# A change to a kernel

A Trainium2 kernel in raw Bass for eight cores. Each change is traced through the code before it is run; then its result is given, and at the end why.

## The inputs

From the reference program:

~~~python
D_MODEL = 1024
BATCH = 8
SEQ = 2048
DEPTH = 1
CTX_LEN = 256
GRID_W = 64
CHUNK = 64
EPS = 1e-6
RET_HEADS = 4
RET_DK = 256
RET_DV = 512
RET_QK = RET_HEADS * RET_DK
RET_V = RET_HEADS * RET_DV
ROPE_THETA = 10000.0
ROPE_FREQS = RET_DK // 4
SSD_INNER = 2 * D_MODEL
SSD_HEADDIM = 64
SSD_HEADS = SSD_INNER // SSD_HEADDIM
SSD_GROUPS = 8
SSD_HPG = SSD_HEADS // SSD_GROUPS
SSD_STATE = 128
SSD_BC = SSD_GROUPS * SSD_STATE
SSD_CONV_W = 5
SSD_CONV_DIM = SSD_INNER + 2 * SSD_BC
SSD_NORM_GROUP = SSD_INNER // SSD_GROUPS
N_BRANCH = 2
IN_SIZES = (RET_QK, RET_QK, RET_V, RET_V, SSD_INNER, SSD_CONV_DIM, 2 * SSD_HEADS, N_BRANCH * D_MODEL)
IN_OFFSETS = tuple(int(o) for o in np.cumsum(IN_SIZES)[:-1])
IN_DIM = int(sum(IN_SIZES))
def setup_inputs(seed: int = 0) -> dict:
    key = jax.random.key(seed)
    ks = jax.random.split(key, 20)
    nrm = lambda k, shape, scale: jax.random.normal(k, shape, jnp.float32) * scale
    x = nrm(ks[0], (BATCH, SEQ, D_MODEL), 1.0)
    c = nrm(ks[1], (BATCH, D_MODEL), 1.0)
    ctx = nrm(ks[2], (BATCH, CTX_LEN, D_MODEL), 1.0)
    c_ctx = nrm(ks[3], (D_MODEL,), 1.0)
    w_mod = nrm(ks[4], (DEPTH, D_MODEL, 3 * D_MODEL), 0.5 * D_MODEL ** -0.5)
    b_mod = nrm(ks[5], (DEPTH, 3 * D_MODEL), 0.02)
    norm_pre_w = 1.0 + nrm(ks[6], (DEPTH, D_MODEL), 0.02)
    norm_post_w = 1.0 + nrm(ks[7], (DEPTH, D_MODEL), 0.02)
    w_in = nrm(ks[8], (DEPTH, D_MODEL, IN_DIM), D_MODEL ** -0.5)
    gamma0 = 1.0 - 2.0 ** (-5.0 - np.arange(RET_HEADS))
    ret_decay = (jnp.asarray(np.log(gamma0 / (1.0 - gamma0)), jnp.float32)[None, None, :]
                 + nrm(ks[9], (DEPTH, 2, RET_HEADS), 0.1))
    ret_gn_w = 1.0 + nrm(ks[10], (DEPTH, RET_V), 0.02)
    ssd_conv_w = nrm(ks[11], (DEPTH, SSD_CONV_W, SSD_CONV_DIM), SSD_CONV_W ** -0.5)
    ssd_conv_b = nrm(ks[12], (DEPTH, SSD_CONV_DIM), 0.02)
    dt0 = jnp.exp(jax.random.uniform(ks[13], (DEPTH, 2, SSD_HEADS), jnp.float32,
                                     float(np.log(1e-3)), float(np.log(1e-1))))
    ssd_dt_bias = dt0 + jnp.log(-jnp.expm1(-dt0))
    ssd_a_log = jnp.log(jax.random.uniform(ks[14], (DEPTH, 2, SSD_HEADS), jnp.float32, 1.0, 16.0))
    ssd_D = 1.0 + nrm(ks[15], (DEPTH, SSD_HEADS), 0.1)
    ssd_norm_w = 1.0 + nrm(ks[16], (DEPTH, SSD_INNER), 0.02)
    w_ret_o = nrm(ks[17], (DEPTH, RET_V, D_MODEL), RET_V ** -0.5)
    w_ssd_o = nrm(ks[18], (DEPTH, SSD_INNER, D_MODEL), SSD_INNER ** -0.5)
    w_out = nrm(ks[19], (DEPTH, D_MODEL, D_MODEL), D_MODEL ** -0.5)
    return {'x': x, 'c': c, 'ctx': ctx, 'c_ctx': c_ctx, 'w_mod': w_mod, 'b_mod': b_mod,
            'norm_pre_w': norm_pre_w, 'norm_post_w': norm_post_w, 'w_in': w_in,
            'ret_decay': ret_decay, 'ret_gn_w': ret_gn_w, 'ssd_conv_w': ssd_conv_w,
            'ssd_conv_b': ssd_conv_b, 'ssd_dt_bias': ssd_dt_bias, 'ssd_a_log': ssd_a_log,
            'ssd_D': ssd_D, 'ssd_norm_w': ssd_norm_w, 'w_ret_o': w_ret_o, 'w_ssd_o': w_ssd_o,
            'w_out': w_out}
~~~

## The kernel

This version passes the check below. Parts that the changes do not touch are left out, as marked.

~~~python
import numpy as np
import ml_dtypes
from contextlib import ExitStack
import concourse.bass as bass
import concourse.mybir as mybir
from concourse.bass_utils import run_bass_kernel_spmd
F32 = mybir.dt.float32
BF16 = mybir.dt.bfloat16
AF = mybir.ActivationFunctionType
ALU = mybir.AluOpType
EPS = 1e-6
NTOK = 2304
# ... lines 13 to 18 left out
class Counts:
# ... lines 20 to 33 left out
    def step(self, name, *key):
        s, b = self.base(name)
        self.n[b] += 1
        self.seen[(name,) + key] = (name, self.n[b])
        return s, 1
# ... lines 39 to 43 left out
    def at(self, name, *key):
        return self.sem(name), self.table.get((name,) + key, (name, 1))[1]
    def slot(self, name, slot, *key):
        s, b = self.base(name + str(slot))
        self.n[b] += 16
        self.seen[(name,) + key] = (name + str(slot), self.n[b])
        return s, 16
# ... lines 51 to 53 left out
def emit_program(table):
# ... lines 55 to 82 left out
    w_in_v = w_in_d.rearrange("(kc p) n -> p kc n", p=128)
# ... lines 84 to 86 left out
    with ExitStack() as st:
        ct = Counts(nc, st, table)
        uid = [0]
        def sb(name, shape, dt, stack=st):
            uid[0] += 1
            return stack.enter_context(nc.sbuf_tensor("s%d_%s" % (uid[0], name), list(shape), dt))
        ps_all = st.enter_context(nc.psum_tensor("ps_all", [128, 4096], F32))
        def bank(i, n=1):
            return ps_all[:, i * 512:(i + n) * 512]
# ... lines 96 to 112 left out
        bwd_tiles = [1, 0] + list(range(17, 2, -1))
# ... lines 114 to 228 left out
        def stage_r(ph):
# ... lines 230 to 257 left out
            units = [("kc", 0)] + [("k", 0, b, t) for b in range(4) for t in range(2)] + [("v", 0, t) for t in range(18)]
# ... lines 259 to 290 left out
            def on_pe():
# ... lines 292 to 345 left out
                def back_state(h, s):
# ... lines 347 to 357 left out
                def fwd_state(h, c):
                    if c < 0:
                        pe.wait_ge(*ct.at("sbu", h, 6))
                    else:
                        pe.wait_ge(*ct.at("sfu", h, c - 1))
                    state(h, "sfm", c, c, [Kf[:, 2 * c + 2 + kt, :] for kt in range(2)], 2)
# ... lines 364 to 537 left out
            def on_dve():
# ... lines 539 to 565 left out
                def fwd_update(h, c):
                    dve.wait_ge(*ct.at("sfm", h, c))
                    if c < 0:
                        dve.wait_ge(*ct.at("Sb", h, 7))
                        dve.tensor_copy(out=S32[:], in_=bank(2, 2)).then_inc(*ct.step("sfu", h, c))
                    else:
                        dve.wait_ge(*ct.at("Sf", h, c))
                        dve.scalar_tensor_tensor(out=S32[:], in0=S32[:], scalar=g256[:, h:h + 1], in1=bank(2, 2), op0=ALU.mult, op1=ALU.add).then_inc(*ct.step("sfu", h, c))
# ... lines 574 to 641 left out
            def on_pool():
                def weights(h, u):
                    if h > 0:
                        pool.wait_ge(*ct.at("rproj", (("k", h - 1, 3, 1), ("q", h - 1, 3, 1), ("v", h - 1, 17), ("g", h - 1, 15))[u]))
                    c0 = (1024 + h * 256, h * 256, 2048 + h * 512, 4096 + h * 512)[u]
                    pool.dma_start(out=wR[u][:], in_=w_in_v[:, :, c0:c0 + (256 if u < 2 else 512)]).then_inc(*ct.slot("wr", u, h, u))
# ... lines 648 to 698 left out
        def stage_p(ph):
            wdt = sb("wdt", [128, 8, 64], BF16, ph)
            ssdc = sb("ssdc", [128, NC_SSD], F32, ph)
            identf = sb("identfP", [128, 128], F32, ph)
# ... lines 703 to 793 left out
            def on_dve():
# ... lines 795 to 802 left out
                dve.scalar_tensor_tensor(out=dt[:].rearrange(flat), in0=xd[:].rearrange(flat), scalar=0.0, in1=ee[:].rearrange(flat),
                                         op0=ALU.max, op1=ALU.add).then_inc(*ct.step("dts", 0))
                dve.wait_ge(*ct.at("dts", 0))
                dve.tensor_tensor(out=aa[:], in0=dt[:], in1=Aneg[:].unsqueeze(1).broadcast_to([128, 18, 64]), op=ALU.mult).then_inc(*ct.step("aa", 0))
                dve.tensor_scalar(out=lnd[:].rearrange(flat), in0=dt[:].rearrange(flat), scalar1=1e-37, scalar2=None, op0=ALU.max).then_inc(*ct.step("lnd", 0))
                for d in range(2):
                    dve.wait_ge(*ct.at("wrx", d, 1))
                    dve.tensor_tensor(out=wall[:, d, :, :], in0=wr[:, d, :, :], in1=dt[:, :, d * 32:(d + 1) * 32], op=ALU.mult)
# ... lines 811 to 813 left out
                for s in range(17):
                    dve.tensor_copy(out=ET[:, s, 1, :], in_=et[:, 1, bwd_tiles[s], :])
                for q in range(4):
                    dve.wait_ge(*ct.at("lnT", q))
                    dve.wait_ge(*ct.at("ATc", q))
                    dve.tensor_tensor(out=YT[:, q * 512:(q + 1) * 512], in0=bank(obank[q])[0:64, :], in1=AT[:, q * 512:(q + 1) * 512], op=ALU.subtract).then_inc(*ct.step("YTs", q))
                for s in (1, 2):
# ... lines 821 to 823 left out
                    dve.tensor_tensor(out=rA[:], in0=(AT if s == 1 else rA)[:], in1=spA[s - 1][:], op=ALU.subtract).then_inc(*ct.step("res", "A", s))
                    dve.wait_ge(*ct.at("spl", "Y", s - 1))
                    if s == 2:
                        dve.wait_ge(*ct.at("res", "Y", 1))
# ... lines 828 to 833 stand in the diff
            on_act()
            on_dve()
            on_pool()
        def stage_s(ph):
            XB = [sb("XB%d" % i, [128, 18, 384], BF16, ph) for i in range(2)]
            BT = [sb("BT%d" % i, [128, 2308], BF16, ph) for i in range(2)]
            CT = sb("CT", [128, 2308], BF16, ph)
            xsT = [sb("xsT%d" % i, [128, 2308], BF16, ph) for i in range(2)]
            raw = [sb("raw%d" % i, [128, 2312], F32, ph) for i in range(2)]
# ... lines 843 to 849 stand in the diff
            xwb = [sb("xwb%d" % i, [128, 256], BF16, ph) for i in range(4)]
            xwf = [sb("xwf%d" % i, [128, 256], BF16, ph) for i in range(2)]
            EL = sb("EL", [47, 2, 512], BF16, ph)
            ER = sb("ER", [47, 2, 4, 512], BF16, ph)
            gi = [sb("gi%d" % i, [128, 2, 256], BF16, ph) for i in range(2)]
            Dec = [sb("Dec%d" % i, [128, 2, 512], F32, ph) for i in range(2)]
            Ms = [sb("Ms%d" % i, [128, 2, 4, 128], BF16, ph) for i in range(2)]
            szT = sb("szT", [128, 2, NLAT], BF16, ph)
            e2 = [sb("e2_%d" % i, [128, 2, 256], F32, ph) for i in range(2)]
# ... lines 859 to 870 stand in the diff
            def chan(g, k):
                return (16 + g, g * 2, g * 2 + 1, 24 + g)[k]
            def slot_units(g, c):
# ... lines 874 to 878 left out
                    out = [("p", g, k, b) for b in ((0, 1), (2,), (3,), (4,))[j]]
                elif k == 3:
# ... lines 881 to 905 stand in the diff
            def ubank(u):
# ... lines 907 to 912 stand in the diff
                return bank(2 + (c // 2) % 2).rearrange("p (q t) -> p q t", q=2)[:, :, (c % 2) * 128:(c % 2) * 128 + 128]
            def on_sp():
                def quad(m):
# ... lines 916 to 918 left out
                    for d in range(2):
                        r0 = d * 32 + g * 4
                        sp.dma_start(out=ER[32 * d:32 * d + 3, m % 2, :, :], in_=XA_d[:, r0:r0 + 4, q * 512:(q + 1) * 512]).then_inc(*ct.slot("erow", m % 2, m, "x", d))
                        for s in range(3):
                            sp.dma_start(out=EL[32 * d + 3 + 4 * s:32 * d + 7 + 4 * s, m % 2, :], in_=YA_d[s, r0:r0 + 4, q * 512:(q + 1) * 512]).then_inc(*ct.slot("erow", m % 2, m, s, d))
                def y_store(g, p):
                    n = g * 8 + p
                    sp.wait_ge(*ct.at("fin", g, p))
                    sp.dma_start(out=ysT_d[g * 256:(g + 1) * 256, p * 256:(p + 1) * 256].rearrange("(fc p) t -> p fc t", p=128), in_=ysT[n % 2][:]).then_inc(*ct.slot("ysd", n % 2, n))
                sp.dma_start(out=negm[:].rearrange("p a b -> p (a b)"), in_=negm_d[:, :]).then_inc(*ct.dma("sconst", 0))
                sp.dma_start(out=identf[:], in_=identf_d[:, :]).then_inc(*ct.dma("sconst", 1))
# ... lines 930 to 934 left out
                for n in range(128):
# ... lines 936 to 945 stand in the diff
            def on_pe():
                def begin(u):
                    i = unit_no[u]
                    if i >= 2:
                        pe.wait_ge(*ct.at(*freed(units[i - 2])))
                    return ubank(u)
                def project(u):
                    ps = begin(u)
                    g, k, b = u[1:]
                    t0, w, r0 = nblocks(k)[b]
                    if b == 0:
                        pe.wait_ge(*ct.landed("ws", g, k))
                    for kc in range(8):
                        ins = pe.matmul(ps[:, 0:w], lhsT=wx[k % 2][:, kc, :], rhs=hT[:, kc, t0:t0 + w], start=(kc == 0), stop=(kc == 7))
                    ins.then_inc(*ct.step("sproj", u))
                def z_unit(u):
                    ps = begin(u)
                    g, blk, fc = u[1:]
                    if blk == 0 and fc == 0:
                        pe.wait_ge(*ct.landed("ws", g, 4))
                    for kc in range(8):
                        ins = pe.matmul(ps, lhsT=wz[:, kc, fc * 128:(fc + 1) * 128], rhs=hT[:, kc, 256 + blk * 512:768 + blk * 512], start=(kc == 0), stop=(kc == 7))
                    ins.then_inc(*ct.step("sproj", u))
                def exponents(g, c):
                    m = g * 4 + c // 4
# ... lines 971 to 978 stand in the diff
                        o = (c % 4) * 128
                        pe.matmul(bank(d).rearrange("p (r i) -> p r i", r=4), lhsT=EL[32 * d:32 * d + 15, m % 2, o:o + 128], rhs=ER[32 * d:32 * d + 15, m % 2, :, o:o + 128],
                                  start=False, stop=True).then_inc(*ct.step("E", g, c, d))
# ... lines 982 to 999 stand in the diff
                    u0 = ytok(2 + c)
                    pe.matmul(bank(5)[:, 0:256], lhsT=CT[:, u0:u0 + 128], rhs=Sf_st[c % 2][:], start=True, stop=True)
                    pe.matmul(bank(5)[:, 256:512], lhsT=CT[:, u0:u0 + 128], rhs=Sb_st[:, c, :], start=True, stop=True).then_inc(*ct.step("inter", g, c))
                def squares(g, p):
                    u = ("ssq", g, p)
                    ps = begin(u)
                    pe.wait_ge(*ct.at("sq", g, p))
                    for q in range(2):
                        ins = pe.matmul(ps[:, 0:256], lhsT=onesb[:], rhs=sqb[p % 2][:, q, :], start=(q == 0), stop=(q == 1))
                    ins.then_inc(*ct.step("ssq", g, p))
                def outputs(g, c):
                    yb = ybank(c)
                    p = c // 2
                    if c % 2 == 0:
                        if p >= 2:
                            pe.wait_ge(*ct.at("zm", g, p - 2))
                        elif g > 0:
                            pe.wait_ge(*ct.at("zm", g - 1, 6 + p))
                    if c == 0:
                        pe.wait_ge(*ct.at("dD", g))
                    pe.wait_ge(*ct.at("Ms", g, c))
                    pe.wait_ge(*ct.at("gi", g, c))
                    for q in range(2):
                        for d in range(2):
                            pe.matmul(yb[:, q, :], lhsT=gi[c % 2][:, d, q * 128:(q + 1) * 128], rhs=identb[:], start=(q == 0 and d == 0), stop=False, skip_group_check=True)
                    for r in range(4):
                        o = yb[64 * (r % 2):64 * (r % 2) + 64, r // 2, :]
                        x = XB[g % 2][:, 2 + c, r * 64:(r + 1) * 64]
                        pe.matmul(o, lhsT=x, rhs=dD[:, 0, r, :], start=False, stop=False, skip_group_check=True)
                        pe.matmul(o, lhsT=x, rhs=dD[:, 1, r, :], start=False, stop=False, skip_group_check=True)
                        pe.matmul(o, lhsT=x, rhs=Ms[c % 2][:, 0, r, :], start=False, stop=False, skip_group_check=True)
                        ins = pe.matmul(o, lhsT=x, rhs=Ms[c % 2][:, 1, r, :], start=False, stop=True, skip_group_check=True)
                    ins.then_inc(*ct.step("ymm", g, c))
                def transposes(u):
                    ps = begin(u).bitcast(BF16)
                    g, f, j = u[1:]
                    if j == 0:
                        pe.wait_ge(*ct.at("conv", g, f))
# ... lines 1038 to 1041 left out
                    ins.then_inc(*ct.step("xtr_s", u))
                def back_state(g, s):
# ... lines 1044 to 1052 stand in the diff
                    pe.wait_ge(*ct.at("xwf", g, t))
                    pe.matmul(ps[:, 0:256], lhsT=XB[g % 2][:, t, 256:384], rhs=xwf[t % 2][:], start=True, stop=True).then_inc(*ct.step("fmm", g, t))
                for b in range(5):
                    project(("p", 0, 0, b))
                for G in range(-1, 8):
                    for c in range(16):
                        if G >= 0:
                            if c < 14:
# ... lines 1061 to 1100 stand in the diff
                    if c >= 2:
                        act.wait_ge(*ct.at("Ms", g, c - 2))
                    elif g > 0:
                        act.wait_ge(*ct.at("Ms", g - 1, 14 + c))
                    for d in range(2):
                        act.wait_ge(*ct.at("E", g, c, d))
                        act.activation(out=Dec[c % 2][:, d, :], in_=bank(d), func=AF.Exp).then_inc(*ct.step("Dec", g, c, d))
                def raw_copy(u):
                    g, k, b = u[1:]
                    t0, w, r0 = nblocks(k)[b]
                    if b == 0:
                        if k >= 2:
                            act.wait_ge(*ct.at("tap", g, k - 2, 4))
                        elif g > 0:
                            act.wait_ge(*ct.at("tap", g - 1, k + 2, 4))
                        elif k < 2:
                            act.wait_ge(*ct.at("pad", 0))
                    act.wait_ge(*ct.at("sproj", u))
                    act.activation(out=raw[k % 2][:, r0:r0 + w], in_=ubank(u)[:, 0:w], func=AF.Copy).then_inc(*ct.step("raw", *u[1:]))
                def conv(g, k):
                    act.wait_ge(*ct.at("tap", g, k, 4))
                    bias = vecs[:, V_CONVB + chan(g, k):V_CONVB + chan(g, k) + 1]
                    if k == 3 and g > 0:
                        act.wait_ge(*ct.at("sc", g - 1, 15))
                        act.wait_ge(*ct.at("inter", g - 1, 15))
                    if k == 3:
                        act.activation(out=CT[:, 260:2308], in_=acc[:, 260:2308], func=AF.Silu, bias=bias).then_inc(*ct.step("conv", g, k))
                    else:
                        dst = (BT[g % 2], xsT[0], xsT[1])[k]
                        act.activation(out=dst[:], in_=acc[:], func=AF.Silu, bias=bias).then_inc(*ct.step("conv", g, k))
                def z_silu(u):
                    g, blk, fc = u[1:]
                    act.wait_ge(*ct.at("sproj", u))
                    if g > 0:
                        act.wait_ge(*ct.at("zm", g - 1, 2 * blk + 1))
                    act.activation(out=szT[:, fc, blk * 512:(blk + 1) * 512], in_=ubank(u), func=AF.Silu).then_inc(*ct.step("sz", *u[1:]))
                def square(g, p):
                    act.wait_ge(*ct.at("zm", g, p))
                    if p >= 2:
                        act.wait_ge(*ct.at("ssq", g, p - 2))
                    elif g > 0:
                        act.wait_ge(*ct.at("ssq", g - 1, 6 + p))
                    act.activation(out=sqb[p % 2][:], in_=e2[p % 2][:], func=AF.Square).then_inc(*ct.step("sq", g, p))
                def root(g, p):
                    act.wait_ge(*ct.at("ssq", g, p))
                    if p >= 2:
                        act.wait_ge(*ct.at("fin", g, p - 2))
                    elif g > 0:
                        act.wait_ge(*ct.at("fin", g - 1, 6 + p))
                    act.activation(out=rb[p % 2][:], in_=ubank(("ssq", g, p))[:, 0:256], func=AF.Ln, scale=1.0 / 256.0, bias=epsc[:, 0:1]).then_inc(*ct.step("rbl", g, p))
                    act.wait_ge(*ct.at("rbl", g, p))
                    act.activation(out=rb[p % 2][:], in_=rb[p % 2][:], func=AF.Exp, scale=-0.5).then_inc(*ct.step("rb", g, p))
                def xb_copy(u):
                    g, f, j = u[1:]
                    act.wait_ge(*ct.at("xtr_s", u))
                    act.activation(out=XB[g % 2][:, j * 6:j * 6 + 6, (256, 0, 128)[f]:(256, 0, 128)[f] + 128],
# ... lines 1157 to 1163 stand in the diff
                        act.wait_ge(*ct.at("inter", g, c - 2))
                    elif g > 0:
                        act.wait_ge(*ct.at("inter", g - 1, 14 + c))
                    act.activation(out=Sf_st[c % 2][:], in_=Sf32[(c + 1) % 2][:], func=AF.Copy).then_inc(*ct.step("Sfc", g, c))
# ... lines 1168 to 1170 left out
                for G in range(-1, 8):
                    for c in range(16):
# ... lines 1173 to 1213 stand in the diff
                    u = 0 if k < 3 else 260
                    if kk == 0:
                        dve.wait_ge(*ct.at("raw", g, k, len(nblocks(k)) - 1))
                        if k > 0:
                            dve.wait_ge(*ct.at("conv", g, k - 1))
                        elif g > 0:
                            dve.wait_ge(*ct.at("conv", g - 1, 3))
                        dve.tensor_scalar(out=acc[:, u:2308], in0=raw[k % 2][:, u:2308], scalar1=wk, scalar2=None, op0=ALU.mult).then_inc(*ct.step("tap", g, k, 0))
                    else:
                        dve.wait_ge(*ct.at("tap", g, k, kk - 1))
                        dve.scalar_tensor_tensor(out=acc[:, u:2308], in0=raw[k % 2][:, u + kk:2308 + kk], scalar=wk, in1=acc[:, u:2308],
                                                 op0=ALU.mult, op1=ALU.add).then_inc(*ct.step("tap", g, k, kk))
                def masked(g, c):
                    dve.wait_ge(*ct.at("sc", g, c))
                    dve.wait_ge(*ct.at("Dec", g, c, 1))
                    if c >= 2:
                        dve.wait_ge(*ct.at("ymm", g, c - 2))
                    elif g > 0:
                        dve.wait_ge(*ct.at("ymm", g - 1, 14 + c))
                    dve.tensor_tensor(out=Ms[c % 2][:].rearrange("p d r i -> p (d r) i"), in0=bank(4)[:, 0:128].unsqueeze(1).broadcast_to([128, 8, 128]),
                                      in1=Dec[c % 2][:].rearrange("p d (r i) -> p (d r) i", r=4), op=ALU.mult).then_inc(*ct.step("Ms", g, c))
                def scaled_inter(g, c):
# ... lines 1236 to 1240 left out
                    dve.tensor_tensor(out=gi[c % 2][:].rearrange("p d (r q) -> p d r q", q=64), in0=bank(5).rearrange("p (d r q) -> p d r q", d=2, r=4),
                                      in1=ecs[:, c, :, g * 4:(g + 1) * 4].unsqueeze(3).broadcast_to([128, 2, 4, 64]), op=ALU.mult).then_inc(*ct.step("gi", g, c))
                def gated(g, p):
                    dve.wait_ge(*ct.at("ymm", g, 2 * p + 1))
                    dve.wait_ge(*ct.at("sz", g, p // 2, 1))
                    if p >= 2:
                        dve.wait_ge(*ct.at("sq", g, p - 2))
                        dve.wait_ge(*ct.at("fin", g, p - 2))
                    elif g > 0:
                        dve.wait_ge(*ct.at("sq", g - 1, 6 + p))
                        dve.wait_ge(*ct.at("fin", g - 1, 6 + p))
                    dve.tensor_tensor(out=e2[p % 2][:], in0=bank(2 + p % 2).rearrange("p (q t) -> p q t", q=2), in1=szT[:, :, p * 256:(p + 1) * 256], op=ALU.mult).then_inc(*ct.step("zm", g, p))
                def finish(g, p):
                    n = g * 8 + p
                    dve.wait_ge(*ct.at("rb", g, p))
                    if n >= 2:
                        dve.wait_ge(*ct.landed("ysd", n - 2))
                    dve.tensor_tensor(out=ysT[n % 2][:], in0=e2[p % 2][:], in1=rb[p % 2][:].unsqueeze(1).broadcast_to([128, 2, 256]), op=ALU.mult).then_inc(*ct.step("fin", g, p))
                def heads(tile):
                    return tile[:].rearrange("p (r q) -> p r q", q=64)
                def decay(g, s, d):
                    return ET[:, s, d, g * 4:(g + 1) * 4].unsqueeze(2).broadcast_to([128, 4, 64])
                def back_update(g, s):
                    if s == 0:
# ... lines 1265 to 1279 stand in the diff
                        dve.wait_ge(*ct.at("fmm", g, 0))
                        if g > 0:
# ... lines 1282 to 1285 left out
                    dve.tensor_tensor(out=heads(Tf32), in0=heads(Sf32[(t - 1) % 2]), in1=decay(g, t, 0), op=ALU.mult).then_inc(*ct.step("fmul", g, t))
# ... lines 1287 to 1290 left out
                    dve.tensor_tensor(out=Sf32[t % 2][:], in0=Tf32[:], in1=ps, op=ALU.add).then_inc(*ct.step("fadd", g, t))
                for G in range(-1, 8):
                    for c in range(16):
                        k, j = c // 4, c % 4
                        if G < 7 and j == 3:
                            tap(G + 1, k, 4)
                        if G >= 0:
# ... lines 1298 to 1320 stand in the diff
            def on_pool():
# ... lines 1322 to 1328 stand in the diff
                    elif g > 0 and k < 2:
                        pool.wait_ge(*ct.at("sproj", ("p", g - 1, k + 2, len(nblocks(k + 2)) - 1)))
                    c0 = 8192 + chan(g, k) * 128 if k < 4 else 6144 + g * 256
                    pool.dma_start(out=(wx[k % 2] if k < 4 else wz)[:], in_=w_in_v[:, :, c0:c0 + (128 if k < 4 else 256)]).then_inc(*ct.slot("ws", k % 2 if k < 4 else 2, g, k))
                def skip_weights(g):
                    if g > 0:
# ... lines 1335 to 1350 stand in the diff
                def back_x(g, s):
                    if s >= 4:
                        pool.wait_ge(*ct.at("bmm", g, s - 4))
                    if s == 0:
                        pool.wait_ge(*ct.at("xbev", g, 2, 2))
                    weighted(g, xwb[s % 4], bwd_tiles[s], 1).then_inc(*ct.step("xwb", g, s))
                def fwd_x(g, t):
# ... lines 1358 to 1365 stand in the diff
                for rv in raw:
                    for (p0, p1) in ((0, 2), (258, 262), (2310, 2312)):
                        ins = pool.memset(rv[:, p0:p1], 0.0)
# ... lines 1369 to 1390 stand in the diff
            on_dve()
            on_pool()
        def stage_o(ph):
# ... lines 1394 to 1408 left out
            def on_sp():
                def y_load(br, tb):
                    if br == 1:
                        sp.wait_ge(*ct.at("oo", unit(3, tb, 1)))
                    sp.dma_start(out=yB[:, tb, :, :], in_=(yrT_d if br == 0 else ysT_d)[:, tb * 512:(tb + 1) * 512].rearrange("(kc p) t -> p kc t", p=128)).then_inc(*ct.slot("yb", tb, br, tb))
# ... lines 1414 to 1475 left out
            def on_act():
                def weights(n, q):
                    i = n * 8 + q
                    act.wait_ge(*ct.landed("wst", i))
                    if q == 0 and n >= 2:
                        act.wait_ge(*ct.at("oo", unit(n - 2, 3, 1)))
                    fac = V_GNW if n < 4 else V_SNW
                    for j in range(2):
                        kc = q * 2 + j
                        ins = act.activation(out=wo[n % 2][:, kc, :], in_=wst[i % 2][:, j, :], func=AF.Identity,
                                             scale=vecs[:, fac + kc:fac + kc + 1])
                    ins.then_inc(*ct.step("wcast", i))
# ... lines 1488 to 1539 left out
            def on_pool():
# ... lines 1541 to 1547 left out
                for n in range(8):
                    if n >= 4:
                        for tb in range(4):
                            for f in range(2):
# ... lines 1552 to 1554 left out
                                pool.tensor_tensor(out=mdst, in0=mdst, in1=tm[u % 2][:], op=ALU.add).then_inc(*ct.step("madd", u))
                    if n + 2 < 8:
                        gate_weights(n + 2)
                    if n == 1:
                        pool.dma_start(out=wf[:], in_=w_out_d.rearrange("(kc p) n -> p kc n", p=128)).then_inc(*ct.slot("wfl", 0, 0))
                for t in range(16):
                    pool.wait_ge(*ct.landed("xf", t // 4 * 4 + 3))
                    pool.wait_ge(*ct.at("scl", t))
                    pool.tensor_tensor(out=oF[t % 4][:], in0=oF[t % 4][:], in1=xF[t], op=ALU.add).then_inc(*ct.step("res", t))
# ... lines 1564 to 1568 left out
        for label, stage in enumerate((stage_h, stage_r, stage_p, stage_s, stage_o)):
            with ExitStack() as ph:
                stage(ph)
            if stage is stage_r:
                early.close()
# ... lines 1574 to 1579 stand in the diff
            join(label)
        return nc, ct.seen
# ... lines 1582 to 1584 left out
def host_constants():
# ... lines 1586 to 1611 left out
    return dict(identb=identb, erc=erc, ropet=ropet, dlt=dlt, io=io, ko=ko, ssdc=ssdc, negm=negm,
                identf=np.eye(128, dtype=np.float32))
# ... lines 1614 to 1649 left out
~~~

## The check

Each version is built for the chip and then run in the instruction-level simulator with its race detector on. The run must end, and the outputs must be finite and agree with the reference within bounds. A version can fail by a data race, a semaphore race, a deadlock, NaN or inf, wrong values, a read of memory that it has not written, or a refusal by the build. The simulator fills memory that was never written with NaN and refuses most reads of bytes that still belong to an earlier tile.

## Change 1, to the kernel above

~~~diff
--- before.py
+++ after.py
@@ -828,6 +828,9 @@
                     dve.tensor_tensor(out=rY[:], in0=(YT if s == 1 else rY)[:], in1=spY[s - 1][:], op=ALU.subtract).then_inc(*ct.step("res", "Y", s))
             def on_pool():
                 pool.dma_start(out=wdt[:], in_=w_in_v[:, :, 12288:12352]).then_inc(*ct.slot("wdt", 0, 0))
+                pool.dma_start(out=wx[0][:], in_=w_in_v[:, :, 8192 + 16 * 128:8192 + 17 * 128]).then_inc(*ct.slot("ws", 0, 0, 0))
+                pool.dma_start(out=wx[1][:], in_=w_in_v[:, :, 8192:8320]).then_inc(*ct.slot("ws", 1, 0, 1))
+                pool.dma_start(out=wz[:], in_=w_in_v[:, :, 6144:6400]).then_inc(*ct.slot("ws", 2, 0, 4))
                 pool.wait_ge(*ct.at("xyst", "Y", 2))
             on_sp()
             on_pe()
@@ -843,7 +846,7 @@
             acc = sb("acc", [128, 2308], F32, ph)
             Sb_st = sb("Sb_st", [128, 16, 256], BF16, ph)
             Sf_st = [sb("Sf_st%d" % i, [128, 256], BF16, ph) for i in range(2)]
-            Sb32 = [sb("Sb32_%d" % i, [128, 256], F32, ph) for i in range(2)]
+            Sb32 = [sb("Sb32_%d" % i, [128, 256], F32, ph) for i in range(4)]
             Sf32 = [sb("Sf32_%d" % i, [128, 256], F32, ph) for i in range(2)]
             Tb32 = sb("Tb32", [128, 256], F32, ph)
             Tf32 = sb("Tf32", [128, 256], F32, ph)
@@ -859,12 +862,11 @@
             sqb = [sb("sqb%d" % i, [128, 2, 256], BF16, ph) for i in range(2)]
             rb = [sb("rb%d" % i, [128, 256], F32, ph) for i in range(2)]
             ysT = [sb("ysT%d" % i, [128, 2, 256], BF16, ph) for i in range(2)]
-            wz = sb("wzS", [128, 8, 256], BF16, ph)
-            wx = [sb("wxS%d" % i, [128, 8, 128], BF16, ph) for i in range(2)]
             negm = sb("negm", [128, 2, 512], BF16, ph)
             identf = sb("identf", [128, 128], F32, ph)
             onesb = sb("onesb", [128, 128], BF16, ph)
             dD = sb("dD", [128, 2, 4, 128], BF16, ph)
+            dDt = sb("dDt", [128, 4, 128], F32, ph)
             epsc = sb("epsc", [128, 1], F32, ph)
             def nblocks(k):
                 return ([] if k == 3 else [(0, 256, 2)]) + [(256 + q * 512, 512, 262 + q * 512) for q in range(4)]
@@ -881,25 +883,25 @@
                     out = [("p", g, k, j)]
                 if c >= 4 and c % 4 < 3:
                     out.append(("t", g, c // 4 - 1, c % 4))
-                if c in (7, 11, 15):
-                    out += [("z", g, (c - 7) // 4, 0), ("z", g, (c - 7) // 4, 1)]
+                if c % 4 == 3:
+                    out += [("z", g, c // 4, 0), ("z", g, c // 4, 1)]
                 return out
             units = [("p", 0, 0, b) for b in range(5)]
             for G in range(-1, 8):
                 for c in range(16):
-                    if G >= 0 and c < 14:
-                        units.append(("fs", G, c + 3))
-                    if G >= 0 and c >= 2 and c % 2 == 0:
-                        units.append(("ssq", G, c // 2 - 1))
+                    if G >= 0 and c < 13:
+                        units.append(("fs", G, c + 4))
+                    if G >= 0 and c >= 3 and c % 2 == 1:
+                        units.append(("ssq", G, (c - 3) // 2))
                     units += slot_units(G + 1, c)
-                if G < 7:
-                    units += [("z", G + 1, 3, 0), ("z", G + 1, 3, 1)]
-                if G >= 0:
+                if G == 7:
                     units.append(("ssq", G, 7))
-                if G < 7:
+                else:
                     for s in range(17):
-                        if s in (2, 4, 6):
+                        if s in (2, 4, 6, 8):
                             units.append(("fs", G + 1, s // 2 - 1))
+                        if s == 6 and G >= 0:
+                            units.append(("ssq", G, 7))
                         if s in (6, 8, 10, 12, 14) and G < 6:
                             units.append(("p", G + 2, 0, (s - 6) // 2))
             unit_no = {u: i for i, u in enumerate(units)}
@@ -907,6 +909,8 @@
                 return bank(6 + unit_no[u] % 2)
             def freed(u):
                 return ({"p": "raw", "z": "sz", "ssq": "rbl", "t": "xbev", "fs": "fadd"}[u[0]],) + u[1:]
+            def bbank(s):
+                return bank(5 - s % 2)
             def ytok(u0):
                 return u0 * 128 if u0 < 2 else 260 + (u0 - 2) * 128
             def ybank(c):
@@ -936,10 +940,11 @@
                     g, c = n // 16, n % 16
                     if c % 4 == 3 and n // 4 + 2 < 32:
                         quad(n // 4 + 2)
-                    if c >= 2 and c % 2 == 0:
-                        y_store(g, c // 2 - 1)
-                    if c == 0 and g > 0:
-                        y_store(g - 1, 7)
+                    if c >= 4 and c % 2 == 0:
+                        y_store(g, c // 2 - 2)
+                    if c < 2 and g > 0:
+                        y_store(g - 1, 6 + c)
+                y_store(7, 6)
                 y_store(7, 7)
                 for n in (62, 63):
                     sp.wait_ge(*ct.landed("ysd", n))
@@ -971,8 +976,8 @@
                     for d in range(2):
                         if c > 0:
                             pe.wait_ge(*ct.at("Dec", g, c - 1, d))
-                        else:
-                            pe.wait_ge(*ct.at("badd", g, 16 - d))
+                        elif g > 0:
+                            pe.wait_ge(*ct.at("Dec", g - 1, 15, d))
                         if c % 4 == 0 and d == 0:
                             pe.wait_ge(*ct.landed("erow", m, 2, 1))
                         pe.matmul(bank(d), lhsT=identb[:], rhs=negm[:, d, :], start=True, stop=False)
@@ -982,18 +987,16 @@
                 def scores(g, c):
                     if c >= 1:
                         pe.wait_ge(*ct.at("Ms", g, c - 1))
-                    elif g > 0:
-                        pe.wait_ge(*ct.at("Ms", g - 1, 15))
-                    if c == 0:
+                    else:
+                        pe.wait_ge(*ct.at("badd", g, 15))
                         pe.wait_ge(*ct.at("conv", g, 3))
                     u0 = ytok(2 + c)
                     pe.matmul(bank(4)[:, 0:128], lhsT=BT[g % 2][:, u0:u0 + 128], rhs=CT[:, u0:u0 + 128], start=True, stop=True).then_inc(*ct.step("sc", g, c))
                 def inter(g, c):
                     if c >= 1:
                         pe.wait_ge(*ct.at("gi", g, c - 1))
-                    elif g > 0:
-                        pe.wait_ge(*ct.at("gi", g - 1, 15))
-                    if c == 0:
+                    else:
+                        pe.wait_ge(*ct.at("badd", g, 16))
                         pe.wait_ge(*ct.at("conv", g, 3))
                         pe.wait_ge(*ct.at("Scopy", g, 16))
                     pe.wait_ge(*ct.at("Sfc", g, c))
@@ -1044,9 +1047,9 @@
                     if s >= 2:
                         pe.wait_ge(*ct.at("badd", g, s - 2))
                     elif g > 0:
-                        pe.wait_ge(*ct.at("Dec", g - 1, 15, s))
+                        pe.wait_ge(*ct.at("gi" if s == 0 else "Ms", g - 1, 15))
                     pe.wait_ge(*ct.at("xwb", g, s))
-                    pe.matmul(bank(s % 2)[:, 0:256], lhsT=XB[g % 2][:, bwd_tiles[s], 256:384], rhs=xwb[s % 4][:], start=True, stop=True).then_inc(*ct.step("bmm", g, s))
+                    pe.matmul(bbank(s)[:, 0:256], lhsT=XB[g % 2][:, bwd_tiles[s], 256:384], rhs=xwb[s % 4][:], start=True, stop=True).then_inc(*ct.step("bmm", g, s))
                 def fwd_state(g, t):
                     u = ("fs", g, t)
                     ps = begin(u)
@@ -1061,40 +1064,41 @@
                                 exponents(G, c + 2)
                             if c < 15:
                                 inter(G, c + 1)
-                            if c < 14:
-                                fwd_state(G, c + 3)
-                            if c >= 2 and c % 2 == 0:
-                                squares(G, c // 2 - 1)
                             outputs(G, c)
-                        for u in slot_units(G + 1, c):
+                            if c < 13:
+                                fwd_state(G, c + 4)
+                            if c >= 3 and c % 2 == 1:
+                                squares(G, (c - 3) // 2)
+                        new = slot_units(G + 1, c)
+                        for u in new:
                             if u[0] == "p":
                                 project(u)
                             elif u[0] == "t":
                                 transposes(u)
-                            else:
-                                z_unit(u)
                         if G >= 0 and c < 14:
                             scores(G, c + 2)
-                    if G < 7:
-                        z_unit(("z", G + 1, 3, 0))
-                        z_unit(("z", G + 1, 3, 1))
-                    if G >= 0:
-                        squares(G, 7)
+                        for u in new:
+                            if u[0] == "z":
+                                z_unit(u)
                     if G == 7:
+                        squares(7, 7)
                         break
                     g = G + 1
-                    for s in range(17):
-                        back_state(g, s)
-                        if s in (2, 4, 6):
-                            fwd_state(g, s // 2 - 1)
-                        if s in (6, 8, 10, 12, 14) and g < 7:
-                            project(("p", g + 1, 0, (s - 6) // 2))
                     if g == 0:
                         pe.wait_ge(*ct.at("sconst", 2))
                     exponents(g, 0)
+                    for s in range(17):
+                        back_state(g, s)
+                        if s in (2, 4, 6, 8):
+                            fwd_state(g, s // 2 - 1)
+                        if s == 6 and G >= 0:
+                            squares(G, 7)
+                        if s in (6, 8, 10, 12, 14) and g < 7:
+                            project(("p", g + 1, 0, (s - 6) // 2))
+                        if s == 10:
+                            exponents(g, 1)
                     scores(g, 0)
                     inter(g, 0)
-                    exponents(g, 1)
                     scores(g, 1)
             def on_act():
                 def decays(g, c):
@@ -1157,7 +1161,7 @@
                                    in_=ubank(u).bitcast(BF16)[:, 0:768].rearrange("p (a b) -> p a b", b=128), func=AF.Copy).then_inc(*ct.step("xbev", *u[1:]))
                 def back_copy(g, s):
                     act.wait_ge(*ct.at("badd", g, s))
-                    act.activation(out=Sb_st[:, 16 - s, :], in_=Sb32[s % 2][:], func=AF.Copy).then_inc(*ct.step("Scopy", g, s))
+                    act.activation(out=Sb_st[:, 16 - s, :], in_=Sb32[s % 4][:], func=AF.Copy).then_inc(*ct.step("Scopy", g, s))
                 def fwd_copy(g, c):
                     act.wait_ge(*ct.at("fadd", g, c + 1))
                     if c >= 2:
@@ -1173,41 +1177,39 @@
                         if G >= 0:
                             if c < 14:
                                 decays(G, c + 2)
+                            if c >= 3 and c % 2 == 1:
+                                root(G, (c - 3) // 2)
+                            if c < 14:
+                                fwd_copy(G, c + 2)
                             if c >= 2 and c % 2 == 0:
-                                root(G, c // 2 - 1)
-                        new = slot_units(G + 1, c)
-                        for u in new:
+                                square(G, c // 2 - 1)
+                        if c % 4 == 3 and G < 7:
+                            conv(G + 1, c // 4)
+                        for u in slot_units(G + 1, c):
                             if u[0] == "p":
                                 raw_copy(u)
                             elif u[0] == "t":
                                 xb_copy(u)
-                        if G >= 0 and c < 14:
-                            fwd_copy(G, c + 2)
-                        if G >= 0 and c % 2 == 1:
-                            square(G, c // 2)
-                        if c in (3, 7, 11) and G < 7:
-                            conv(G + 1, c // 4)
-                        for u in new:
-                            if u[0] == "z" and c < 15:
+                            else:
                                 z_silu(u)
+                    if G >= 0:
+                        square(G, 7)
                     if G == 7:
                         root(7, 7)
                         break
                     g = G + 1
-                    conv(g, 3)
-                    for blk in (2, 3):
-                        for fc in range(2):
-                            z_silu(("z", g, blk, fc))
-                    if G >= 0:
-                        root(G, 7)
                     for s in range(1, 17):
                         back_copy(g, s)
+                        if s == 4:
+                            decays(g, 0)
                         if s in (5, 7):
                             fwd_copy(g, (s - 5) // 2)
                         if s in (6, 8, 10, 12, 14) and g < 7:
                             raw_copy(("p", g + 1, 0, (s - 6) // 2))
-                    decays(g, 0)
-                    decays(g, 1)
+                        if s == 8 and G >= 0:
+                            root(G, 7)
+                        if s == 11:
+                            decays(g, 1)
             def on_dve():
                 def tap(g, k, kk):
                     wk = vecs[:, V_CONVW + kk * 32 + chan(g, k):V_CONVW + kk * 32 + chan(g, k) + 1]
@@ -1265,15 +1267,15 @@
                         dve.wait_ge(*ct.at("bmm", g, 0))
                         if g > 0:
                             dve.wait_ge(*ct.at("Scopy", g - 1, 16))
-                        dve.tensor_copy(out=Sb32[0][:], in_=bank(0)[:, 0:256]).then_inc(*ct.step("badd", g, 0))
+                        dve.tensor_copy(out=Sb32[0][:], in_=bbank(0)[:, 0:256]).then_inc(*ct.step("badd", g, 0))
                         return
                     dve.wait_ge(*ct.at("badd", g, s - 1))
-                    dve.tensor_tensor(out=heads(Tb32), in0=heads(Sb32[(s - 1) % 2]), in1=decay(g, s, 1), op=ALU.mult).then_inc(*ct.step("bmul", g, s))
-                    if s >= 3:
-                        dve.wait_ge(*ct.at("Scopy", g, s - 2))
+                    dve.tensor_tensor(out=heads(Tb32), in0=heads(Sb32[(s - 1) % 4]), in1=decay(g, s, 1), op=ALU.mult).then_inc(*ct.step("bmul", g, s))
+                    if s >= 5:
+                        dve.wait_ge(*ct.at("Scopy", g, s - 4))
                     dve.wait_ge(*ct.at("bmul", g, s))
                     dve.wait_ge(*ct.at("bmm", g, s))
-                    dve.tensor_tensor(out=Sb32[s % 2][:], in0=Tb32[:], in1=bank(s % 2)[:, 0:256], op=ALU.add).then_inc(*ct.step("badd", g, s))
+                    dve.tensor_tensor(out=Sb32[s % 4][:], in0=Tb32[:], in1=bbank(s)[:, 0:256], op=ALU.add).then_inc(*ct.step("badd", g, s))
                 def fwd_update(g, t):
                     ps = ubank(("fs", g, t))[:, 0:256]
                     if t == 0:
@@ -1298,23 +1300,27 @@
                             if c < 15:
                                 masked(G, c + 1)
                                 scaled_inter(G, c + 1)
-                            if c < 14:
-                                fwd_update(G, c + 3)
-                            if c >= 2 and c % 2 == 0:
-                                finish(G, c // 2 - 1)
+                            if c >= 4 and c % 2 == 0:
+                                finish(G, c // 2 - 2)
                             if c % 2 == 1:
                                 gated(G, c // 2)
                         if G < 7 and j < 3:
                             if j == 0:
                                 tap(G + 1, k, 0)
                             tap(G + 1, k, j + 1)
-                    if G >= 0:
-                        finish(G, 7)
+                        if G >= 0 and c < 13:
+                            fwd_update(G, c + 4)
                     if G == 7:
+                        finish(7, 6)
+                        finish(7, 7)
                         break
                     for s in range(17):
                         back_update(G + 1, s)
-                        if s in (2, 4, 6):
+                        if s == 1 and G >= 0:
+                            finish(G, 6)
+                        if s == 10 and G >= 0:
+                            finish(G, 7)
+                        if s in (2, 4, 6, 8):
                             fwd_update(G + 1, s // 2 - 1)
                     masked(G + 1, 0)
                     scaled_inter(G + 1, 0)
@@ -1322,7 +1328,7 @@
                 def weights(g, k):
                     if g > 7:
                         return
-                    if k == 4 and g > 0:
+                    if k == 4:
                         pool.wait_ge(*ct.at("sproj", ("z", g - 1, 3, 1)))
                     elif k in (2, 3):
                         pool.wait_ge(*ct.at("sproj", ("p", g, k - 2, len(nblocks(k - 2)) - 1)))
@@ -1335,16 +1341,12 @@
                         pool.wait_ge(*ct.at("ymm", g - 1, 15))
                     else:
                         pool.wait_ge(*ct.at("sconst", 2))
-                    if g > 0:
-                        pool.wait_ge(*ct.at("fin", g - 1, 6))
-                        pool.wait_ge(*ct.at("sq", g - 1, 6))
-                    dDt = e2[0][:].rearrange("p d (r i) -> p (d r) i", i=128)
-                    pool.tensor_tensor(out=dDt, in0=identf[:].unsqueeze(1).broadcast_to([128, 4, 128]),
+                    pool.tensor_tensor(out=dDt[:], in0=identf[:].unsqueeze(1).broadcast_to([128, 4, 128]),
                                        in1=rowss[:, R_D - RS + g * 4:R_D - RS + g * 4 + 4].unsqueeze(2).broadcast_to([128, 4, 128]), op=ALU.mult).then_inc(*ct.step("dDx", g, 0))
                     pool.wait_ge(*ct.at("dDx", g, 0))
-                    pool.tensor_copy(out=dD[:, 0, :, :], in_=dDt).then_inc(*ct.step("dDx", g, 1))
+                    pool.tensor_copy(out=dD[:, 0, :, :], in_=dDt[:]).then_inc(*ct.step("dDx", g, 1))
                     pool.wait_ge(*ct.at("dDx", g, 1))
-                    pool.tensor_tensor(out=dD[:, 1, :, :], in0=dDt, in1=dD[:, 0, :, :], op=ALU.subtract).then_inc(*ct.step("dD", g))
+                    pool.tensor_tensor(out=dD[:, 1, :, :], in0=dDt[:], in1=dD[:, 0, :, :], op=ALU.subtract).then_inc(*ct.step("dD", g))
                 def weighted(g, out, t, d):
                     return pool.tensor_tensor(out=out[:].rearrange("p (r q) -> p r q", q=64), in0=XB[g % 2][:, t, 0:256].rearrange("p (r q) -> p r q", q=64),
                                               in1=wall[:, d, t, g * 4:(g + 1) * 4].unsqueeze(2).broadcast_to([128, 4, 64]), op=ALU.mult)
@@ -1358,8 +1360,6 @@
                     if t >= 2:
                         pool.wait_ge(*ct.at("fmm", g, t - 2))
                     weighted(g, xwf[t % 2], t, 0).then_inc(*ct.step("xwf", g, t))
-                for k in (0, 1, 4):
-                    weights(0, k)
                 pool.memset(EL[:], 1.0).then_inc(*ct.step("el1", 0))
                 pool.memset(onesb[:], 1.0)
                 pool.memset(epsc[:], EPS).then_inc(*ct.step("epsc", 0))
@@ -1369,22 +1369,22 @@
                 ins.then_inc(*ct.step("pad", 0))
                 for G in range(-1, 8):
                     for c in range(16):
-                        if G >= 0 and c < 14:
-                            fwd_x(G, c + 3)
+                        if G >= 0 and c < 13:
+                            fwd_x(G, c + 4)
                         if c in (0, 4) and G < 7:
                             weights(G + 1, 2 + c // 4)
                         if c in (8, 12):
                             weights(G + 2, c // 4 - 2)
-                        if c == 2 and G >= 0:
-                            weights(G + 1, 4)
                     if G == 7:
                         break
                     for s in range(17):
                         back_x(G + 1, s)
-                        if s in (2, 4, 6):
+                        if s in (2, 4, 6, 8):
                             fwd_x(G + 1, s // 2 - 1)
                         if s == 3:
                             skip_weights(G + 1)
+                        if s == 12:
+                            weights(G + 2, 4)
             on_sp()
             on_pe()
             on_act()
@@ -1574,6 +1574,8 @@
                 mid = ExitStack()
                 ET = sb("ET", [128, 17, 2, 32], F32, mid)
                 wall = sb("wall", [128, 2, 18, 32], F32, mid)
+                wz = sb("wzS", [128, 8, 256], BF16, mid)
+                wx = [sb("wxS%d" % i, [128, 8, 128], BF16, mid) for i in range(2)]
                 ecs = sb("ecs", [128, 16, 2, 32], F32, mid)
             if stage is stage_s:
                 mid.close()
~~~

### Trace

1. The diff in order, no judgement yet:
- stage_p `on_pool`: three weight DMAs into `wx[0]`, `wx[1]`, `wz`, semaphores ws0, ws1, ws2.
- `Sb32` goes from 2 to 4 tiles. `wz`/`wx` move to `mid`. New `dDt`, 2 KiB.
- `slot_units`: z at every c%4==3. `units` reordered: fs at c+4, ssq at odd c, a fourth fs at s=8, ssq 7 at s=6.
- `bbank(s)` gives bank 5 (even s) or 4 (odd s) instead of banks 0/1.
- SP: y_store two chunks later.
- PE: waits of `exponents`, `scores`, `inter`, `back_state`; new order of the main and backward loops.
- ACT: new order of root, fwd_copy, square, conv, z_silu; decays and root(G,7) inside the s loop.
- DVE: `Sb32[s % 4]`, finish and fwd_update moved.
- Pool: `dDt`, initial weights removed, `weights(G+2, 4)` at s=12.

2. Are the moved weights written before their first read? `project(("p",0,0,0))` waits on `ct.landed("ws", 0, 0)`, and the new DMA records key (0,0) through `ct.slot("ws", 0, 0, 0)`. Likewise (0,1) and (0,4). The sources agree: chan(0,0)=16 gives 8192+2048, chan(0,1)=0 gives 8192, and z gives 6144. `mid` is filled when `stage is stage_r` ends, before stage_p, and closes after stage_s. What `join` does to semaphores is left out, so persistence across it cannot be settled here.

3. Space in stage_s, in bytes per partition. XB 27648, BT 9232, CT 4616, xsT 9232, raw 18496, acc 9232 and Sb_st 8192 make 86648. Sf_st 1024, Sb32 4096, Sf32 2048, Tb32+Tf32 2048, xwb 2048, xwf 1024, EL 2048, ER 8192, gi 2048, Dec 8192, Ms 4096, szT 8192, e2 4096, sqb 2048, rb 2048 and ysT 2048 bring 141944. negm, identf, onesb, dD and dDt add 6912: 148856. mid has 4352+4608+4096+8192=21248, and a bf16 hT over 8x2304 would be 36864: about 206968. The Trainium skill's SBUF page puts usable space near 208 KiB, 212992. The small vectors are left out, so the total is not exact; nothing printed exceeds the limit.

4. Can banks 4 and 5 collide between the backward pass and its neighbours? back_state(g,0) writes bank 5 after `gi` (g-1,15), its last reader. s=1 writes bank 4 after `Ms` (g-1,15). Later s waits badd(s-2), the same bank. `scores(g,0)` waits badd 15 (bank 4) and `inter(g,0)` badd 16 (bank 5). Exponents keep banks 0/1 and wait for Dec(g-1,15,d). Closed.

5. Sb32 with four tiles: badd s overwrites the tile of s-4, and the DVE waits Scopy(s-4) for s>=5. Tile 0 at s=4 held s=0, which has no Scopy; its reader is bmul(1), and badd(1) waited on it. At a new group s=0 waits Scopy(g-1,16), and ACT completion there covers earlier copies in its FIFO. Closed.

6. Main loop, G=0, c=5. PE: exponents(7) needs Dec(6), from ACT c=4. inter(6) needs Sfc(6), from ACT c=4. fwd_state(9) needs raw(1,2,1) and squares(1) needs sq(1), both from ACT c=4. ACT c=5: root(1), whose ssq is PE c=5; fwd_copy(7) needs fadd(8), DVE c=4. DVE c=5: masked(6), then gated(2), which needs sq(0) and fin(0), at ACT c=2 and DVE c=4. No cycle. At c=15, root(6) meets squares(6), and z(G+1,3,*) follows conv(G+1,3), whose tap 4 the DVE issues at the head of c=15. Closed.

7. SP: quad(4) is issued at (0,11), after y_store(0,3) at c=10, whose fin is DVE c=10. The early `exponents(1,0)` therefore has its rows on the way. y_store(0,6) and (0,7) run at n=16 and 17, with fins at DVE s=1 and s=10. Coverage p=0..5, then 6, 7; closed.

8. `dDt`: written and read only by Pool, with waits dDx 0 and dDx 1. The next group first waits ymm(g-1,15), which follows the dD wait. The old waits on e2[0] go with the old alias. `weights(G+2,4)` waits sproj of z(G+1,3,1), issued at c=15. Closed.

9. Backward pass, g=0 (G=-1): no ssq entry. The units are z(0,3,0), z(0,3,1), fs0, fs1, fs2, p(1,0,0), fs3, p(1,0,1), and so on. fs3 waits on the unit two before it, fs2, freed by fadd 2 on the DVE at s=6. ACT at s=8 runs raw_copy(p(1,0,1)), whose matmuls follow fs3. It proceeds.

10. Backward pass, g=1 (G=0). The list built for s=6 is fs(1,2), ssq(0,7), p(2,0,0); for s=8 it is fs(1,3), p(2,0,1). Calling fs(1,2) index j, ssq is j+1, p(2,0,0) j+2, fs(1,3) j+3, p(2,0,1) j+4. PE follows the same order: `fwd_state(g, s // 2 - 1)`, `squares(G, 7)`, `project(...)`. Does each `begin` get its release?
- ssq (j+1) waits fadd(1,1), DVE s=4. sq(0,7) was issued after ACT's c loop. Passes.
- p(2,0,0) (j+2) waits fadd(1,2), DVE s=6. Passes, and ACT's raw_copy at s=6 follows.
- fs(1,3) (j+3) waits `freed(units[i - 2])`, which is ssq(0,7): `rbl` (0,7).

11. Who increments `rbl` (0,7)? Only `root(G, 7)` on ACT, in the s=8 trip. That trip reads, in order, `back_copy(g, s)`; `if s in (6, 8, 10, 12, 14) and g < 7: raw_copy(("p", g + 1, 0, (s - 6) // 2))`; then `if s == 8 and G >= 0: root(G, 7)`. back_copy(1,8) needs badd(1,8), whose bmm PE issued before fwd_state(3), so it passes. The next instruction, raw_copy(p(2,0,1)), opens with `act.wait_ge(*ct.at("sproj", u))`. Its block is 1, so no pad or tap wait intervenes, and sproj must count p(2,0,1).

12. Could sproj reach that count otherwise? PE issues project(p(2,0,1)) in s=8, after fwd_state(1,3). `begin` there is blocked on rbl(0,7). ACT's queue is in order by the Trainium skill's PSUM page, and its wait stands before root(0,7) in program order. So PE waits for ACT's root, ACT waits for PE's projection, and neither passes. sproj increments come only from PE's projections and z units, the last before this being p(2,0,0). No other engine's timing changes this.

13. The remaining backward waits would be in order: finish(G,7) at DVE s=10 needs rb(0,7), so it stalls behind the same cycle. decays(g,1) at s=11 needs E(g,1), PE s=10, also behind it. These are consequences.

14. Ranking: no race or bank conflict shows in the printed lines before g=1. The unseen join and the exact SBUF sum remain open but point to no fault. The cycle between PE `fwd_state(1,3)` and ACT `raw_copy(("p",2,0,1))` occurs on every schedule in the first backward pass with G>=0. The forecast is a deadlock there.

Verdict before the run: it deadlocks (chance of passing: 3 in 100).

### Result

The version deadlocked.

~~~text
DeadlockException: Deadlock detected!
simulate(): machine quiescent with 5 timeline(s) still parked — deadlock:
  Core 0: PE waits for ACT, ACT waits for PE.
  Core 0: PE is stuck at I-9341 (EventSemaphore, just before kernel.py:1057): s_rbl (Sem222) is 7 and must be >= 8. ACT I-16454 (Activation, kernel.py:1154) would add 1, but comes 4 instructions after I-16450, where ACT is stuck; 56 more instructions would add to it.
  Core 0: ACT is stuck at I-16450 (EventSemaphore, just before kernel.py:1123): s_sproj (Sem200) is 55 and must be >= 56. PE I-9352 (Matmult, kernel.py:964) would add 1, but comes 11 instructions after I-9341, where PE is stuck; 160 more instructions would add to it.
  Core 0: SP is stuck at I-7623 (EventSemaphore, just before kernel.py:931): s_fin (Sem197) is 7 and must be >= 8. DVE I-19077 (TensorTensor, kernel.py:1260) would add 1, but comes 16 instructions after I-19061, where DVE is stuck; 56 more instructions would add to it.
  Core 0: PL is stuck at I-21973 (EventSemaphore, just before kernel.py:1351): s_bmm (Sem207) is 26 and must be >= 27. PE I-9355 (Matmult, kernel.py:1052) would add 1, but comes 14 instructions after I-9341, where PE is stuck; 109 more instructions would add to it.
  Core 0: DVE is stuck at I-19061 (EventSemaphore, just before kernel.py:1293): s_fmm (Sem210) is 20 and must be >= 21. PE I-9343 (Matmult, kernel.py:1057) would add 1, but comes 2 instructions after I-9341, where PE is stuck; 115 more instructions would add to it.
~~~

## Trying a fix

Steps 10 to 12 found it: PE I-9341 needs s_rbl 8, root(0,7), while ACT I-16450 needs s_sproj 56, p(2,0,1). A repair must run root before that raw_copy; swapping them in trip s=8 keeps unit order, and the main loop already roots first.

~~~diff
--- before.py
+++ after.py
@@ -1205,8 +1205,8 @@
                         if s in (5, 7):
                             fwd_copy(g, (s - 5) // 2)
+                        if s == 8 and G >= 0:
+                            root(G, 7)
                         if s in (6, 8, 10, 12, 14) and g < 7:
                             raw_copy(("p", g + 1, 0, (s - 6) // 2))
-                        if s == 8 and G >= 0:
-                            root(G, 7)
                         if s == 11:
                             decays(g, 1)
~~~

At s=8 root(G,7) needs only ssq(G,7), issued by PE at s=6, and fin(G,5) from DVE c=14. Its rbl releases fwd_state(g,3), then the projection and raw_copy follow. No space or count changes. The remaining risk is a second fault in groups 1 to 7, which the simulator has not reached; the bank, tile and queue waits recounted there show no cycle, so a pass is likely. Chance of passing: 88 in 100.

The patched version passed the check.

The run confirms that the swap removes this cycle and that no second fault shows in the simulator; the patched version was not run on a chip. It cures the fault: the wait for `rbl` stays, and only ACT's order changes. It gives up issuing that `raw_copy` ahead of `root`. The end of the s = 6 trip would also do. "A repair must run root before that raw_copy" is too strict: moving the unit `("ssq", G, 7)` and `squares(G, 7)` behind the projection of the s = 8 trip would also take `rbl` out of the way of `fwd_state(g, 3)` (not run). "groups 1 to 7, which the simulator has not reached" is false: group 1 had already reached s = 8 of its backward pass.

## Why change 1 failed

The rule comes from the code's `freed(units[i - 2])` plus in-order ACT issue: a queue must issue each release before any wait on work that the producer issues after the matching `begin`. The Trainium skill's PSUM page calls ScalarE's queue strict FIFO. Before the change, the unit `("ssq", G, 7)` and `root(G, 7)` both stood ahead of the s loop, so no backward trip put a wait in front of that release. The semaphore cycle would also hang a chip (not run).

The trace in hindsight. The forecast of a deadlock was right, and steps 10 to 12 decided it. Their indices j to j+4 match the code.

Step 1 is slightly false: "y_store two chunks later" holds for p = 0 to 6, but p = 7 moves from c = 0 to c = 1, one chunk.

Steps 2 and 3 left open what `join` does to semaphores and the exact SBUF total. The patched version keeps both choices and passed the check, which settles them for the check only. Step 3's sum recounts to 206968 with the assumed hT. The trace named no second fault, and the run showed none.

To carry over. When banks rotate through a unit list and unit i waits for the release of unit i - 2, check after a reordering that the consuming queue issues each release before any wait on a unit the producer issues after that `begin`. Walk the passes that hold an extra unit too, here the `ssq` present only when `G >= 0`.
